# A change to a kernel

A Trainium2 kernel in raw Bass. Each change is traced through the code before it is run; then its result is given, and at the end why.

## The inputs

From the reference program:

~~~python
D_MODEL = 1024
BATCH = 1
SEQ = 256
DEPTH = 2
CHUNK = 64
EPS = 1e-6
N_A = DEPTH // 2
N_B = DEPTH - N_A
A_CHUNK = 128
A_DFF = 2 * D_MODEL
A_GROUPS = 8
A_GROUP_DIM = A_DFF // A_GROUPS
B_HEADS = 16
B_HEAD_DIM = D_MODEL // B_HEADS
N_LEFT_CHUNKS = 8
BAND = (N_LEFT_CHUNKS + 1) * CHUNK
MAX_REL = 256
ATTN_SCALE = B_HEAD_DIM ** -0.5
NEG_INF = -1e30
FFN_HIDDEN = -(-8 * D_MODEL // (3 * 256)) * 256
DEPTH_2 = 1
MEM_LEN = 256
HEAD_DIM = 64
NSA_HEADS = 8
NSA_KV_HEADS = 2
NSA_GROUP = NSA_HEADS // NSA_KV_HEADS
SB_HEADS = 8
MIX_WIDTH = (NSA_HEADS + SB_HEADS) * HEAD_DIM
CMP_LEN = 32
CMP_STRIDE = 16
CMP_HIDDEN = 256
SEL_BLOCK = 64
SEL_TOPK = 16
WINDOW = 512
Q_BLOCK = 128
ROT_DIM = HEAD_DIM // 4
ROPE_THETA = 500000.0
MEM_HEADS = 4
D_FF = 2816
NORM_EPS = 1e-6
NEG = -1e30
FORCE_SCORE = 1e4
KV_W = NSA_KV_HEADS * HEAD_DIM
IN_COLS = sum(IN_SPLITS)
_drawn_inputs = setup_inputs
def setup_inputs(seed=0):
    out = dict(first_inputs(seed))
    for name, value in second_inputs(seed + 1).items():
        if name != "x":
            out[name + "_2"] = value
    return out
def setup_inputs(seed=0):
    import zlib
    import numpy as np
    out = dict(_drawn_inputs(seed))
    spreads = {}
    factors = {'a_sgu_norm': 5.47,
     'kv_norm': 8.0,
     'b_norm': 8.0,
     'b_rel_bias': 5.303,
     'ffn_norm': 2.988,
     'nsa_q_norm_2': 8.0,
     'nsa_kc_norm_2': 8.0,
     'nsa_ks_norm_2': 8.0,
     'nsa_kw_norm_2': 8.0,
     'cmp_pos_k_2': 8.0,
     'cmp_pos_v_2': 3.128,
     'mem_x_norm_2': 8.0,
     'mem_kv_norm_2': 8.0,
     'mem_q_norm_2': 8.0,
     'mem_k_norm_2': 8.0,
     'ffn2_norm_2': 3.257}
    for name, (base, spread) in spreads.items():
        noise = np.random.default_rng([zlib.crc32(name.encode()), seed]).standard_normal(out[name].shape)
        drawn = base * np.exp(spread * noise) if base else spread * noise
        out[name] = __import__('jax').numpy.asarray(drawn.astype(out[name].dtype))
    for name, factor in factors.items():
        out[name] = (out[name] * factor).astype(out[name].dtype)
    return out
~~~

## The kernel

This version passes the check below. Parts that the changes do not touch are left out, as marked.

~~~python
from contextlib import ExitStack
import numpy as np
import concourse.bass as bass
from concourse import mybir
P = 128
F32 = mybir.dt.float32
F32R = mybir.dt.float32r
I32 = mybir.dt.int32
ALU = mybir.AluOpType
ACT = mybir.ActivationFunctionType
AX_X = mybir.AxisListType.X
TOK = 256
TT = TOK // P
D = 1024
KD = D // P
HEAD = 64
# ... lines 17 to 25 left out
B_HEADS = 16
# ... lines 27 to 36 left out
BLK = 512
# ... lines 38 to 57 left out
def build(nc, ins, out):
# ... lines 59 to 138 left out
    def banks(k):
        n_at[0] += k
        return n_at[0] - k
    def splits(k):
        m_at[0] += k
        return banks(k), m_at[0] - k
# ... lines 145 to 154 left out
        return dict(norm=tr, c=c, tr=t, cd=blocks(2), mem=between)
# ... lines 156 to 162 left out
    def banks_list(n):
        return list(range(banks(n), n_at[0]))
    def freed(n):
        before = len([x for x in ACT_FREED if x < n])
        return (s_afree, before + 1) if n in ACT_FREED else (s_tfree, n + 1 - before)
# ... lines 168 to 176 left out
    N_MIX = banks(16)
    M_MIX = m_at[0]
    m_at[0] += 8
    C_WOUT = blocks(2)
    F = [ffn_numbers()]
    T_KV = tile_splits()
    T_Q = tile_splits()
# ... lines 184 to 203 stand in the diff
    F.append(ffn_numbers())
    T_MIX2 = tile_splits()
    C_MIN = blocks(4)
    N_CSEL = banks(1)
    N_SB = [banks(4)]
    N_HEADS = banks(3)
    N_SB.append(banks(4))
    ACT_FREED = [n + h for n in N_SB for h in range(4)]
    C_MKV = blocks(1)
    STEPS2 = [(0, 0, (0, 1, 2, 3)), (0, 1, (0, 1, 2, 3))] + [(1, w, js) for w in range(2) for js in ((0, 1), (2, 3))]
    K_SW = 12
    N_S2, N_P2, T_ON = [], [], []
    N_S2.append(banks(2))
    N_S2.append(banks(2))
    N_P2.append(banks(2))
    N_CHT = banks(1)
    N_S2.append(banks(2))
    N_P2.append(banks(2))
    N_CKV = banks(2)
    N_S2.append(banks(2))
    N_P2.append(banks(2))
# ... lines 225 to 227 left out
    N_P2.append(banks(2))
    N_CP = banks(1)
    N_S2.append(banks(2))
    N_P2.append(banks(2))
    N_CO = banks(2)
    T_ON.append(splits(1))
    N_P2.append(banks(2))
    N_MKT = banks(1)
    T_ON.append(splits(1))
    C_MO = blocks(2)
    K_MATT = 24
    T_MX, N_MQT, N_S3, N_P3, T_MEMO = [splits(2), splits(2)], [], [], [], []
    N_MQT.append(banks(1))
    N_S3.append(banks(2))
    N_P3.append(banks(2))
    N_MQT.append(banks(1))
    N_S3.append(banks(2))
    T_MEMO.append(splits(1))
    N_P3.append(banks(2))
    T_FFN3 = [splits(2)]
    T_MEMO.append(splits(1))
# ... lines 249 to 255 stand in the diff
        def sem(name):
            return ctx.enter_context(nc.semaphore(name))
        acc = [ctx.enter_context(nc.psum_tensor(f"acc{i}", [P, BLK], F32)) for i in range(4)]
        tb = [ctx.enter_context(nc.psum_tensor(f"turn{i}", [P, BLK], F32)) for i in range(4)]
        raw = sb("raw", [P, RAW, UNIT])
# ... lines 261 to 274 left out
        xn = sb("xn", [P, TT, D])
# ... lines 276 to 279 left out
        after = sb("after", [P, P])
# ... lines 281 to 301 left out
        with ExitStack() as s:
# ... lines 303 to 305 left out
            val = sb("val", [P, TT, D], where=s)
            sc1 = sb("sc1", [P, 2, 2, BLK], where=s)
            pt1 = sb("pt1", [P, 2, BLK], where=s)
            mx1 = sb("mx1", [P, 12, 4], where=s)
            nm1 = sb("nm1", [P, 12, 4], where=s)
            sum1 = sb("sum1", [P, TT, B_HEADS], where=s)
            rs1 = sb("rs1", [P, TT, B_HEADS], where=s)
# ... lines 313 to 347 left out
                cmp_hl = [sb(f"cmp_{x}", [P, 2, 16, 32], F32R, where=s2) for x in ("high", "low")]
# ... lines 349 to 386 left out
        s_turned = sem("bank_filled")
        s_thi = sem("turned_high")
        s_tfree = sem("bank_read")
# ... lines 390 to 393 left out
        s_vstat = sem("v_squares")
        s_spr = sem("spatial_scaled")
        s_prod = sem("mixed_ready")
        s_max = sem("score_max")
        s_exp = sem("exp_done")
# ... lines 399 to 404 stand in the diff
        s_mixl = sem("mixer_loads")
        s_meml = sem("memory_loaded")
        s_ang = sem("angles_reduced")
        s_trig = sem("trig_done")
# ... lines 409 to 420 left out
        s_afree = sem("stick_weights")
# ... lines 422 to 441 left out
        def xt_rows(buf, hl, t, q):
            return xt[buf][:, hl, 4 * q:4 * q + 4, t * P:(t + 1) * P]
# ... lines 444 to 448 left out
        def spread(ap, dims):
            return bass.AP(ap.tensor, ap.offset, [list(ap.ap[0])] + dims)
# ... lines 451 to 483 left out
        def _(pool):
            chain = [0]
            def link(i):
                chain[0] += 1
                i.then_inc(s_pch, 1)
                pool.wait_ge(s_pch, chain[0])
# ... lines 490 to 514 left out
            def rsqrt_of(dst, src, n, width, ready, value, done):
                pool.wait_ge(ready, value)
# ... lines 517 to 565 left out
            pool.wait_ge(s_read, F[0]["cd"] + 2)
            table = ins["b_rel_bias"]
            pool.dma_start(rel[:], bass.AP(table.tensor, 2 * TOK + 1 - 384, [[1, P], [2 * TOK + 1, B_HEADS], [1, TOK]])
                           ).then_inc(s_stage, 16)
            pool.wait_ge(s_stage, 16)
# ... lines 571 to 576 stand in the diff
            pool.dma_start(xn[:], ins["mem_2"][0].rearrange("(t p) d -> p t d", p=P)).then_inc(s_meml, 16)
            for i, name in enumerate(("mem_q_norm_2", "mem_k_norm_2")):
                pool.dma_start(mgain[:, i], across(ins[name], HEAD)).then_inc(s_meml, 16)
            row_rsqrts(2)
            load_gain(G_FINAL)
            load_gain(G_FFN2)
            row_rsqrts(4)
            load_gain(G_MIX)
# ... lines 585 to 587 left out
            for i, v in enumerate(THETA ** (-np.arange(0, ROT, 2, dtype=np.float32) / np.float32(ROT))):
                link(nc.gpsimd.memset(freq[:, i:i + 1], float(np.float32(v))))
            link(nc.gpsimd.memset(posi[:], 0))
            for i, name in enumerate(("nsa_q_norm_2", "nsa_ks_norm_2", "nsa_kw_norm_2", "nsa_kc_norm_2")):
                pool.dma_start(gain12[:, i, :], across(ins[name], HEAD)).then_inc(s_mixl, 16)
            for i, x in enumerate("kv"):
# ... lines 594 to 607 left out
        def _(act):
            done = [0]
            def split_to(n):
                for u in range(done[0], min(n, N_UNITS)):
# ... lines 612 to 615 left out
                    nc.scalar.activation(w_hi[:, u % RING, 0:kt * w], raw[:, u % RAW, 0:kt * w],
                                         ACT.Copy).then_inc(s_hi, 1)
                done[0] = max(done[0], n)
            def squares(r, t, src, ready, value, plain=None):
                act.wait_ge(ready, value)
# ... lines 621 to 625 left out
            def high(n, dst):
                act.wait_ge(s_turned, n + 1)
                src = tb[n % 4][:]
                if len(dst.shape) == 3:
                    src = src.rearrange("p (k n) -> p k n", k=dst.shape[1])
                nc.scalar.activation(dst, src, ACT.Copy).then_inc(s_thi, 1)
# ... lines 632 to 643 left out
            def ffn(f):
                u0, c0, tr = U_FFN[f][0], F[f]["c"], F[f]["tr"]
                for b in range(FFN_NB):
# ... lines 647 to 649 left out
                    if b == 0:
                        act.wait_ge(s_rstd, RSQRTS.index((R_FFN[f], 1)) + 1)
# ... lines 652 to 665 left out
            def high_half(u, i):
                half = slice(i * UNIT // 2, (i + 1) * UNIT // 2)
                nc.scalar.activation(w_hi[:, u, half], raw[:, u % RAW, half], ACT.Copy).then_inc((s_phi, s_hi)[i], 1)
# ... lines 669 to 701 left out
            norm_stage(R_FFN0, 0, C_WOUT, F[0]["norm"], U_WOUT + 8)
            ffn(0)
            norm_stage(R_KV, 1, F[0]["cd"], T_KV, U_V)
            def read_values(b):
                act.wait_ge(s_used, U_V + 2 * b + 2)
                for t in range(TT):
                    last = nc.scalar.activation(val[:, t, b * BLK:(b + 1) * BLK], acc[2 * ((C_V + b) % 2) + t][:],
                                                ACT.Copy)
                last.then_inc(s_read, 1)
            def read_kq(i):
                act.wait_ge(s_used, U_KQ + i + 1)
                dst = (kt_, qt)[i % 2][:, 2 * (i // 2):2 * (i // 2) + 2, :].rearrange("p k n -> p (k n)")
                nc.scalar.activation(dst, acc[2 - 2 * (i % 2)][:], ACT.Copy).then_inc(s_kq, 1)
            def exps(i):
                g, t, js = STEPS1[i]
                nk = keys_of(t)
                for half in range(2):
                    act.wait_ge(s_max, 2 * i + half + 1)
                    for e, j in enumerate(js):
                        seg = sc1[:, i % 2, half, e * nk:(e + 1) * nk]
# ... lines 722 to 729 stand in the diff
                high_rows(T_Q, 1, t)
            split_to(U_KQ + 2)
            read_values(1)
            split_to(U_KQ + 4)
            read_kq(0)
# ... lines 735 to 739 left out
            split_to(U_KQ + 7)
            read_kq(3)
            split_to(U_KQ + 8)
            exps(1)
            read_kq(4)
# ... lines 745 to 753 stand in the diff
            read_kq(7)
# ... lines 755 to 760 stand in the diff
            high_rows(F[1]["norm"], 0, 0)
            split_to(U_O + 6)
            squares(R_FFN1, 0, X, s_row, 3, squares_out[:])
            split_to(U_O + 8)
            high_rows(F[1]["norm"], 0, 1)
# ... lines 766 to 772 left out
            high_rows(F[2]["norm"], 0, 0)
# ... lines 774 to 776 left out
            high_rows(F[2]["norm"], 0, 1)
# ... lines 778 to 785 left out
            def read_sqk(b, i):
                act.wait_ge(s_used, U_SQK[b] + i + 1)
                dst = (sqt, skt)[i][:, 2 * b:2 * b + 2, :].rearrange("p k n -> p (k n)")
                nc.scalar.activation(dst, acc[2 * i][:], ACT.Copy).then_inc(s_kq, 1)
            def stick_logs(b):
                if b:
                    act.wait_ge(s_sbpv, b)
                for h in range(4):
                    n = N_SB[b] + h
                    act.wait_ge(s_turned, n + 1)
                    nc.scalar.activation(stick[:, h, :], tb[n % 4][:, 0:384], ACT.Softplus, scale=SCALE).then_inc(s_sp, 1)
            def stick_weights(b):
                for h in range(4):
                    act.wait_ge(s_tri, 4 * b + h + 1)
                    nc.scalar.activation(stick[:, h, :], tb[(N_SB[b] + h) % 4][:, 0:384], ACT.Exp,
                                         scale=SCALE).then_inc(s_afree, 1)
            def stick_high(b):
                act.wait_ge(s_used, U_SQK[1] + 2)
                act.wait_ge(s_sbpv, b + 1)
                nc.scalar.activation(pair(xt_hl(0), 0, 4 + 2 * b), acc[(3, 1)[b]][:], ACT.Copy).then_inc(s_sbhi, 1)
            def exps2(i):
                t, w, js = STEPS2[i]
                nk = keys_of(t)
                for g in range(2):
# ... lines 810 to 815 left out
                    last.then_inc(s_afree, 1)
            def exps3(t):
                for half in range(2):
# ... lines 819 to 825 left out
                    last.then_inc(s_afree, 1)
            def high_memo(t):
                n = T_MEMO[t][0]
                act.wait_ge(s_turned, n + 1)
                nc.scalar.activation(xt[0][:, 0, 0:2, t * P:(t + 1) * P],
                                     tb[n % 4][:, 0:256].rearrange("p (k n) -> p k n", k=2), ACT.Copy).then_inc(s_thi, 1)
            split_to(U_MIN + 6)
            act.wait_ge(s_built, 3)
            nc.scalar.activation(ident_r[:], ident[:], ACT.Copy).then_inc(s_masks, 1)
            nc.scalar.activation(unseen_r[:], unseen[:], ACT.Copy).then_inc(s_masks, 1)
            nc.scalar.activation(ahead_r[:], ahead[:], ACT.Copy).then_inc(s_masks, 1)
# ... lines 837 to 850 left out
            nc.scalar.activation(cmp_hl[0][:], cmp_g, ACT.Copy).then_inc(s_chi, 1)
# ... lines 852 to 910 left out
        def _(dve):
# ... lines 912 to 914 left out
            def link(i):
                chain[0] += 1
                i.then_inc(s_dch, 1)
                dve.wait_ge(s_dch, chain[0])
            def split_to(n):
                for u in range(done[0], min(n, N_UNITS)):
                    kt, w, _ = units[u]
                    dve.wait_ge(s_hi, u + 1)
                    V.tensor_tensor(w_lo[:, u % RING, 0:kt * w], raw[:, u % RAW, 0:kt * w],
                                    w_hi[:, u % RING, 0:kt * w].bitcast(F32), ALU.subtract).then_inc(s_lo, 1)
                done[0] = max(done[0], n)
            def low(n, m, dst, hi):
                dve.wait_ge(s_thi, m + 1)
                src = tb[n % 4][:]
                if len(dst.shape) == 3:
                    src = src.rearrange("p (k n) -> p k n", k=dst.shape[1])
                V.tensor_tensor(dst, src, hi.bitcast(F32), ALU.subtract).then_inc(s_tfree, 1)
# ... lines 932 to 936 left out
            def scaled(src, r, g, t, dst=None, done=None):
                dve.wait_ge(s_rstd, RSQRTS.index((r, t)) + 1)
# ... lines 939 to 942 left out
            def gained(g, t, ready, value):
                dve.wait_ge(ready, value)
                dve.wait_ge(s_gain[g % 2], 16 * (g // 2 + g % 2))
                V.tensor_tensor(xn[:, t, :], X[:, t, :], gain_rows[:, g % 2, :], ALU.mult).then_inc(s_xn, 1)
# ... lines 947 to 1000 left out
            def copy_bank(n, dst, cols=BLK):
                dve.wait_ge(s_turned, n + 1)
                V.tensor_copy(dst, tb[n % 4][:, 0:cols]).then_inc(s_tfree, 1)
            def first_gained(t):
                dve.wait_ge(s_x[t], 16)
                for i in range(2):
                    dve.wait_ge(s_gainp, i + 1)
                    half = slice(i * BLK, (i + 1) * BLK)
                    V.tensor_tensor(xn[:, t, half], X[:, t, half], acc[2 * i + 1][:], ALU.mult).then_inc((s_xh, s_xn)[i], 1)
# ... lines 1010 to 1024 left out
            def mix_steps(b):
                for pos in MIX_AT.get(b, ()):
                    what, gp, i = MIX_ORDER[pos]
                    n = N_MIX + pos
                    if what == "mix":
                        dve.wait_ge(s_turned, n + 1)
                        V.tensor_tensor(mixed[:], tb[n % 4][:], sgu_gain[:, gp * BLK:(gp + 1) * BLK],
                                        ALU.mult).then_inc(s_tfree, 1)
                        dve.wait_ge(s_tfree, n + 1)
# ... lines 1034 to 1060 left out
            norm_stage(0, C_WOUT, U_WOUT + 7, None, R_FFN0, G_FFN0, F[0]["norm"])
# ... lines 1062 to 1065 left out
            def rel_bias(t, half, js, nk):
                first = rel[:, 2 * js[0] + half, 0:nk]
                return bass.AP(first.tensor, first.offset + nk - 1, [list(first.ap[0]), [2 * TOK, len(js)], [-1, nk]])
            def shift(i):
                g, t, js = STEPS1[i]
                nk, nh = keys_of(t), len(js)
                for half in range(2):
                    n = N_S1[i] + half
                    dve.wait_ge(s_turned, n + 1)
                    s3 = sc1[:, i % 2, half, :].rearrange("p (h k) -> p h k", h=nh)
                    V.scalar_tensor_tensor(s3, tb[n % 4][:].rearrange("p (h k) -> p h k", h=nh), SCALE,
                                           rel_bias(t, half, js, nk), ALU.mult, ALU.add).then_inc(s_tfree, 1)
                    dve.wait_ge(s_tfree, n + 1)
                    link(V.tensor_reduce(mx1[:, 2 * i + half, 0:nh], s3, AX_X, ALU.max))
                    V.tensor_scalar(nm1[:, 2 * i + half, 0:nh], mx1[:, 2 * i + half, 0:nh], -1.0, None,
                                    ALU.mult).then_inc(s_max, 1)
            def shares(i):
                for half in range(2):
# ... lines 1084 to 1099 stand in the diff
            split_to(U_KQ + 6)
            dve.wait_ge(s_rel, 1)
            shift(0)
            shares(0)
# ... lines 1104 to 1113 stand in the diff
            low_out(1, 0)
            shares(3)
            split_to(U_O + 3)
            low_out(0, 0)
# ... lines 1118 to 1125 stand in the diff
            low_out(0, 1)
            residual(2, C_O, U_O + 3, 0)
            gained(G_FFN1, 0, s_row, 3)
            split_to(U_O + 5)
            low_rows(F[1]["norm"], 0, 0)
# ... lines 1131 to 1134 left out
            low_rows(F[1]["norm"], 0, 1)
# ... lines 1136 to 1141 left out
            low_rows(F[2]["norm"], 0, 0)
# ... lines 1143 to 1188 left out
            dve.wait_ge(*freed(N_CSEL))
            for i in range(2):
                for g in range(2):
                    V.tensor_tensor(cmp_g[:, i, :, 16 * g:16 * g + N_CMP],
                                    spread(cmp_a[:, i, g, :], [[1, 16], [8, N_CMP]]),
                                    spread(pe_t[:, i, :], [[1, 16], [0, N_CMP]]), ALU.add).then_inc(s_cg, 1)
# ... lines 1195 to 1212 left out
            V.tensor_tensor(cmp_hl[1][:], cmp_g, cmp_hl[0][:].bitcast(F32), ALU.subtract).then_inc(s_clo, 1)
# ... lines 1214 to 1229 left out
            def stick_low(b):
                dve.wait_ge(s_sbhi, b + 1)
                V.tensor_tensor(pair(xt_hl(0), 1, 4 + 2 * b), acc[(3, 1)[b]][:], pair(xt_hl(0), 0, 4 + 2 * b).bitcast(F32),
                                ALU.subtract).then_inc(s_sbo, 1)
            split_to(U_MIN + 15)
            for i in range(2):
                dve.wait_ge(s_turned, N_HEADS + i + 1)
                dst = z[:, :, 2 * i * P:2 * (i + 1) * P].rearrange("p t (j n) -> p j t n", j=2)
                V.tensor_copy(dst, tb[(N_HEADS + i) % 4][:].rearrange("p (j t n) -> p j t n", j=2, t=2)
                              ).then_inc(s_tfree, 1)
# ... lines 1240 to 1243 left out
            def turned_hidden():
                dve.wait_ge(s_turned, N_CHT + 1)
# ... lines 1246 to 1252 left out
                last.then_inc(s_tfree, 1)
# ... lines 1254 to 1259 left out
            def compressed_heads():
                n = N_CKV
                dve.wait_ge(s_turned, n + 1)
                V.tensor_copy(kcn[:, 2, :], tb[n % 4][0:32, 0:HEAD]).then_inc(s_tfree, 1)
                dve.wait_ge(*freed(n))
                link(V.tensor_tensor(kcn[:, 0, :], kcn[:, 2, :], kcn[:, 2, :], ALU.mult))
                V.tensor_reduce(hss[0:32, 24:25], kcn[:, 0, :], AX_X, ALU.add).then_inc(s_hsq, 1)
                dve.wait_ge(s_turned, n + 2)
                V.tensor_tensor(vbd[:], spread(tb[(n + 1) % 4][:], [[0, 8], [1, HEAD]]),
                                spread(heads_of[:], [[1, 8], [0, HEAD]]), ALU.mult).then_inc(s_tfree, 1)
# ... lines 1270 to 1276 left out
            def compressed_scores():
                for g in range(2):
                    n = N_CS + g
                    dve.wait_ge(s_turned, n + 1)
                    V.tensor_tensor(shares[:, :, g],
                                    tb[n % 4][:, 0:P].rearrange("p (t j n) -> p t j n", t=2, j=4),
                                    spread(cmp_add[:], [[16, 2], [0, 4], [1, 16]]), ALU.add).then_inc(s_tfree, 1)
                dve.wait_ge(*freed(N_CS + 1))
                link(V.tensor_reduce(cmx[:], rows, AX_X, ALU.max))
                V.tensor_tensor(rows, rows, spread(cmx[:], [[1, 16], [0, 16]]), ALU.subtract).then_inc(s_cmx, 1)
            def compressed_shares():
                dve.wait_ge(s_cexp, 1)
                for g in range(2):
                    p4 = shares[:, :, g]
                    V.tensor_tensor(p4, p4, spread(cmp_keep[:], [[16, 2], [0, 4], [1, 16]]), ALU.mult).then_inc(s_cp, 1)
# ... lines 1292 to 1299 left out
            def compressed_out():
                for t in range(TT):
                    n = N_CO + t
                    dve.wait_ge(s_turned, n + 1)
                    V.tensor_tensor(heads3(on[:, t, :]), heads3(tb[n % 4][:]), per_head(wgt[:, 0, t, :]), ALU.mult
                                    ).then_inc(s_tfree, 1)
            def largest(n, nh, mx, nm):
                dve.wait_ge(s_turned, n + 1)
# ... lines 1308 to 1313 left out
            def shares2(i):
                for g in range(2):
                    if i:
                        dve.wait_ge(s_pv, K_SW + 2 * i - 1 + g)
                    copy_bank(N_P2[i] + g, pt2[:, g, :])
            def part_out(w, t):
# ... lines 1320 to 1322 left out
                dve.wait_ge(s_pv, K_SW + 2 * last_step + 2)
                V.tensor_tensor(heads3(xn[:, t, w * BLK:(w + 1) * BLK]), heads3(acc[1 + 2 * w][:]),
                                per_head(wgt[:, w + 1, t, :]), ALU.mult).then_inc(s_swr, 1)
            def sum_out(t):
                dve.wait_ge(*freed(N_CO + t))
                dve.wait_ge(s_swr, 2 * t + 2)
                link(V.tensor_tensor(on[:, t, :], on[:, t, :], xn[:, t, 0:BLK], ALU.add))
                V.tensor_tensor(on[:, t, :], on[:, t, :], xn[:, t, BLK:D], ALU.add).then_inc(s_o, 1)
            def low_on(t):
                low(T_ON[t][0], T_ON[t][1], xt_rows(0, 1, t, 0), xt_rows(0, 0, t, 0))
            def memory_keys():
# ... lines 1334 to 1339 left out
                V.tensor_tensor(heads, heads, spread(mrs[:, 8:16], [[4, TT], [1, 4], [0, HEAD]]), ALU.mult).then_inc(s_mq, 1)
# ... lines 1341 to 1346 left out
            def query_squares(t):
# ... lines 1348 to 1351 left out
                dve.wait_ge(s_rstd, RSQRTS.index((R_MEMX, t)) + 1)
                V.scalar_tensor_tensor(sums, sums, rx, spread(rx, [[0, 4]]), ALU.mult, ALU.mult).then_inc(s_hsq, 1)
# ... lines 1354 to 1358 left out
            def turned_queries(t):
                n = N_MQT[t]
                dve.wait_ge(s_turned, n + 1)
                V.tensor_copy(mqt[:, 0:2, t * P:(t + 1) * P], tb[n % 4][:, 0:256].rearrange("p (k n) -> p k n", k=2)
                              ).then_inc(s_tfree, 1)
            def shift3(t):
                for half in range(2):
                    n = N_S3[t] + half
                    mx = mx3[:, 2 * t + half, 0:2]
                    dve.wait_ge(s_turned, n + 1)
# ... lines 1369 to 1376 left out
            def memory_out(t):
                link(V.reciprocal(rs3[:, t, :], sum3[:, t, :]))
                dve.wait_ge(s_pv, K_MATT + 2 * t + 2)
                V.tensor_tensor(xn[:, t, 0:256].rearrange("p (h d) -> p h d", d=HEAD),
                                acc[2 + t][:, 0:256].rearrange("p (h d) -> p h d", d=HEAD),
                                spread(rs3[:, t, :], [[1, 4], [0, HEAD]]), ALU.mult).then_inc(s_o, 1)
            def low_memo(t):
# ... lines 1384 to 1386 left out
                V.tensor_tensor(lo, tb[n % 4][:, 0:256].rearrange("p (k n) -> p k n", k=2), hi.bitcast(F32),
                                ALU.subtract).then_inc(s_tfree, 1)
# ... lines 1389 to 1455 left out
        def _(pe):
            mm = nc.tensor.matmul
            def take(n):
                if n >= 4:
                    pe.wait_ge(*freed(n - 4))
                return tb[n % 4]
            def turn(n, sources, before=None):
                b = take(n)
                for i, src in enumerate(sources):
                    last = nc.tensor.transpose(b[:, i * P:(i + 1) * P], src, ident[:])
                    if i == 0 and before:
                        last.then_inc(before, 1)
                last.then_inc(s_turned, 1)
# ... lines 1469 to 1489 left out
            def by_columns_start(u0, c, src, tr, hooks={}, first_half=None):
                for t in range(TT):
                    tok = slice(t * P, (t + 1) * P)
                    if not (first_half and t == 0):
                        pe.wait_ge(*freed(tr[t][0] + 1))
                    for i in range(4):
# ... lines 1496 to 1498 left out
                        if t == 0 and first_half:
                            first_half(i)
                            pe.wait_ge(*freed(tr[t][0] + i % 2))
# ... lines 1502 to 1556 left out
            def ffn(f, g, tail, hooks={}, late=False):
# ... lines 1558 to 1570 left out
                by_rows_all(ud, FFN_NB, F[f]["cd"], ht_hl, lambda i: pe.wait_ge(*freed(tr[i][0])),
                            lambda: turn_hidden(FFN_NB - 1), tail)
            def mix_steps(b):
                for pos in MIX_AT.get(b, ()):
# ... lines 1575 to 1577 left out
                    if what == "mix":
# ... lines 1579 to 1582 left out
                        last.then_inc(s_turned, 1)
# ... lines 1584 to 1601 left out
            def mixed_turned(i):
                pe.wait_ge(*freed(N_MIX + MIX_ORDER.index(("tr", i // 2, i % 2))))
# ... lines 1604 to 1619 left out
            def scores(i):
                g, t, js = STEPS1[i]
                nk = keys_of(t)
                pe.wait_ge(s_kq, 4 * (g + 1) - 2 * (i % 3 == 0))
                banks2 = [take(N_S1[i] + half) for half in range(2)]
                for e, j in enumerate(js):
                    for half in range(2):
                        rows = slice(HEAD * half, HEAD * half + HEAD)
                        last = mm(banks2[half][:, e * nk:(e + 1) * nk], qt[rows, j, t * P:(t + 1) * P], kt_[rows, j, 0:nk],
                                  start=True, stop=True)
                        if e == len(js) - 1:
                            last.then_inc(s_turned, 1)
            def turn_shares(i):
                for half in range(2):
                    pe.wait_ge(s_exp, 2 * i + half + 1)
                    turn(N_P1[i] + half, [sc1[:, i % 2, half, e * P:(e + 1) * P] for e in range(4)])
            def values(i):
                g, t, js = STEPS1[i]
                nk = keys_of(t)
                if i in (3, 5):
# ... lines 1640 to 1655 stand in the diff
                    if k % 4 == 2 and between:
                        between()
                    pe.wait_ge(s_lo, u + 1)
                    last = product(acc[2 * ((C_O + half) % 2) + t][:], [xt[0][:, hl, k, t * P:(t + 1) * P] for hl in range(2)],
                                   weights(u, k % 2, D, half * BLK, BLK), k == 0, k == KD - 1)
                    if (t, half) == (1, C_O % 2) and k % 2 == 1:
                        last.then_inc(s_used, 1)
                return last
# ... lines 1664 to 1667 left out
            pe.wait_ge(*freed(T_Q[1][0] + 1))
# ... lines 1669 to 1676 left out
            values(0)
            kq_tile(4, 0)
            scores(1)
            kq_tile(4, 1)
            kq_tile(5, 0)
# ... lines 1682 to 1715 stand in the diff
            turn_rows(F[1]["norm"], G_FFN1, 0)
            out_tile(1, near, 1)
            ffn(1, G_FFN1, lambda: turn_rows(F[2]["norm"], G_FFN2, 0), late=True)
            ffn(2, G_FFN2, lambda: turn_rows(T_MIX2, G_MIX, 0))
            by_columns_start(U_MIN, C_MIN, xt_hl(0), T_MIX2, {(0, 3): lambda: turn_rows(T_MIX2, G_MIX, 1)})
            def sqk_tile(b, i, e):
# ... lines 1722 to 1724 left out
                for k in range(KD):
                    last = product(acc[2 * i][:, e * TOK:(e + 1) * TOK], weights(u, k, 256, e * P, P),
# ... lines 1727 to 1729 left out
            def compressed_inputs():
# ... lines 1731 to 1739 left out
                last.then_inc(s_turned, 1)
            def stick_group(j, two, stop):
                diagonal = spread(unseen_r[:], [[0, 2], [1, P]])
                for c0, n, k0 in ((0, TOK, 0), (TOK, P, P)):
                    for half in range(2):
                        rows = slice(HEAD * half, HEAD * half + HEAD)
                        mm(two[half][:, c0:c0 + n], skt[rows, j, k0:k0 + P], sqt[rows, j, TOK - n:TOK],
                           start=k0 == 0, stop=False)
                return [mm(bank[:].rearrange("p (a n) -> p a n", a=2)[:, :, 0:P], ident_r[:], diagonal, start=False, stop=stop)
                        for bank in two]
            def stick_scores(b):
                pe.wait_ge(s_masks, 3)
                for j in range(2):
                    two = [take(N_SB[b] + 2 * j + half) for half in range(2)]
                    for last in stick_group(2 * b + j, two, True):
                        last.then_inc(s_turned, 1)
            def stick_sums(b, j):
                two = [tb[(N_SB[b] + 2 * j + half) % 4] for half in range(2)]
                pe.wait_ge(s_sp, 4 * b + 2 * j + 2)
                stick_group(2 * b + j, two, False)
                for half in range(2):
                    h = 2 * j + half
                    mm(two[half][:, 0:384], upto[:], stick[:, h, :], start=False, stop=False)
# ... lines 1763 to 1769 stand in the diff
                    mm(o[:, c0:c0 + TOK], z[:, 0, v0:v0 + HEAD], stick[:, h, 0:TOK], start=True, stop=False)
                    last = mm(o[:, c0 + P:c0 + TOK], z[:, 1, v0:v0 + HEAD], stick[:, h, TOK:384], start=False, stop=True)
                last.then_inc(s_sbpv, 1)
            def compressed_unit(n):
                i, l0 = n // 2, 8 * (n % 2)
                pe.wait_ge(s_lo, U_CMP + n + 1)
                for l in range(l0, l0 + 8):
                    last = product(acc[0][0:32, i * CMP_HID:(i + 1) * CMP_HID], [x[:, i, l, :] for x in cmp_hl],
                                   weights(U_CMP + n, l % 8, CMP_HID), l == 0, l == 15)
                last.then_inc(s_used, 1)
            def memory_product(i, t):
                pe.wait_ge(s_lo, U_MKV + i + 1)
                for k in range(KD):
                    last = product(acc[2 - 2 * t][:, i * 256:(i + 1) * 256],
# ... lines 1784 to 1787 left out
            def turned_hidden():
# ... lines 1789 to 1793 left out
                last.then_inc(s_turned, 1)
            def compressed_heads():
                pe.wait_ge(*freed(N_CHT))
# ... lines 1797 to 1799 left out
                last.then_inc(s_turned, 1)
# ... lines 1801 to 1803 left out
                last.then_inc(s_turned, 1)
            def compressed_keys():
                pe.wait_ge(s_ckn, 1)
                b = take(N_CKT)
                nc.tensor.transpose(b[:, 0:32], kcn[:, 0:2, :], ident[0:32, 0:32]).then_inc(s_turned, 1)
            def compressed_scores():
                pe.wait_ge(*freed(N_CKT))
                for g in range(2):
# ... lines 1812 to 1818 left out
                    last.then_inc(s_turned, 1)
            def compressed_shares():
# ... lines 1821 to 1825 left out
                last.then_inc(s_turned, 1)
            def compressed_out():
                pe.wait_ge(*freed(N_CP))
                for t in range(TT):
                    b = take(N_CO + t)
                    last = mm(b[:], cmp_st[:, t * P:(t + 1) * P], vbd[:].rearrange("p h d -> p (h d)"), start=True, stop=True)
                    last.then_inc(s_turned, 1)
            def scores2(i):
                t, w, js = STEPS2[i]
                nk, nh = keys_of(t), len(js)
# ... lines 1836 to 1841 left out
                for bank in banks2:
                    mm(bank[:].rearrange("p (h k) -> p h k", h=nh)[:, :, nk - P:nk], ident_r[:],
                       spread(ahead_r[:], [[0, nh], [1, P]]), start=False, stop=True).then_inc(s_turned, 1)
            def turn_shares2(i):
                for g in range(2):
                    pe.wait_ge(*freed(N_S2[i] + g))
                    turn(N_P2[i] + g, [sc2[:, i % 2, g, e * P:(e + 1) * P] for e in range(4)])
            def values2(i):
                t, w, js = STEPS2[i]
                nk = keys_of(t)
                if t == 1 and js[0] == 0:
                    pe.wait_ge(s_swr, w + 1)
                for g in range(2):
                    pe.wait_ge(*freed(N_P2[i] + g))
# ... lines 1856 to 1862 left out
                    last.then_inc(s_pv, 1)
            def turn_on(t):
                pe.wait_ge(s_o, 5 + t)
# ... lines 1866 to 1943 left out
            pe.wait_ge(*freed(T_ON[0][0]))
# ... lines 1945 to 1950 left out
            def memory_query(t):
                pe.wait_ge(s_lo, U_MQ + 1)
                pe.wait_ge(*freed(T_MX[t][0] + 1))
# ... lines 1954 to 1961 left out
            def memory_scores(t):
                pe.wait_ge(*freed(N_MQT[t]))
                two = [take(N_S3[t] + half) for half in range(2)]
                for j in range(2):
                    for half in range(2):
# ... lines 1967 to 1969 left out
                        if j == 1:
                            last.then_inc(s_turned, 1)
            def memory_turn(t):
                for half in range(2):
                    pe.wait_ge(*freed(N_S3[t] + half))
                    turn(N_P3[t] + half, [sc3[:, t, half, e * P:(e + 1) * P] for e in range(4)])
            def memory_values(t):
                for half in range(2):
                    pe.wait_ge(*freed(N_P3[t] + half))
# ... lines 1979 to 1983 left out
                    last.then_inc(s_pv, 1)
            def turn_memo(t):
                pe.wait_ge(s_o, 7 + t)
                turn(T_MEMO[t][0], [xn[:, t, k * P:(k + 1) * P] for k in range(2)])
            def memo_tile(t):
                pe.wait_ge(s_lo, U_MEMO + 1)
                pe.wait_ge(*freed(T_MEMO[t][0]))
# ... lines 1991 to 2000 left out
            pe.wait_ge(*freed(T_ON[1][0]))
# ... lines 2002 to 2046 left out
~~~

## The check

Each version is built for the chip and then run in the instruction-level simulator with its race detector on. The run must end, and the outputs must be finite and agree with the reference within bounds. A version can fail by a data race, a semaphore race, a deadlock, NaN or inf, wrong values, a read of memory that it has not written, or a refusal by the build. The simulator fills memory that was never written with NaN and refuses most reads of bytes that still belong to an earlier tile.

## Change 1, to the kernel above

~~~diff
--- before.py
+++ after.py
@@ -184,20 +184,23 @@
     C_V = blocks(2)
     STEPS1 = [(g, t, [4 * g + j for j in js]) for g in range(2)
               for t, js in ((1, (0, 1)), (1, (2, 3)), (0, (0, 1, 2, 3)))]
-    N_S1, N_P1, T_O = [], [], {}
-    for i in range(3):
+    N_S1, N_P1, N_R1 = [], [], {}
+    OUT_AT = [(1, 0), (0, 0), (1, 1), (0, 1)]
+    for i in range(2):
         N_S1.append(banks(2))
         N_P1.append(banks(2))
     N_S1.append(banks(2))
-    T_O[1, 0] = splits(1)
+    N_R1[1, 0] = banks(1)
     N_P1.append(banks(2))
-    T_O[0, 0] = splits(1)
+    N_S1.append(banks(2))
+    N_R1[0, 0] = banks(1)
+    N_P1.append(banks(2))
     for i in (4, 5):
         N_S1.append(banks(2))
-    for i in (4, 5):
-        N_P1.append(banks(2))
-    T_O[1, 1] = splits(1)
-    T_O[0, 1] = splits(1)
+    N_P1.append(banks(2))
+    N_R1[1, 1] = banks(1)
+    N_P1.append(banks(2))
+    N_R1[0, 1] = banks(1)
     C_O = blocks(2)
     F.append(ffn_numbers(True))
     T_MEM = F[1]["mem"]
@@ -249,7 +252,7 @@
     T_FFN3.append(splits(2))
     C_MEMO = blocks(2)
     F.append(ffn_numbers(tr=T_FFN3))
-    ACT_FREED += [n + g for n in N_S2 + N_S3 for g in range(2)]
+    ACT_FREED += [n + g for n in N_S2 + N_S3 for g in range(2)] + list(N_R1.values())
     with ExitStack() as ctx:
         def sb(name, shape, dt=F32, where=ctx):
             return where.enter_context(nc.sbuf_tensor(name, shape, dt))
@@ -399,6 +402,10 @@
         s_pv = sem("pv_done")
         s_kq = sem("keys_queries_read")
         s_o = sem("attn_out")
+        s_rs = sem("attn_sums_inverted")
+        s_wide = sem("attn_sums_spread")
+        s_ohi = sem("attn_out_high")
+        s_olo = sem("attn_out_low")
         s_xs = sem("x_scaled")
         s_stage = sem("stage_loads")
         s_rel = sem("rel_masked")
@@ -571,6 +578,10 @@
             nc.gpsimd.memset(rel[0:HEAD, :, 0:HEAD], NEG).then_inc(s_rel, 1)
             pool.wait_ge(s_rel, 1)
             load_gain(G_FFN1)
+            for i, (t, g) in enumerate(OUT_AT):
+                pool.wait_ge(s_rs, i + 1)
+                nc.gpsimd.tensor_copy(xn[:, t, g * BLK:(g + 1) * BLK].rearrange("p (h d) -> p h d", d=HEAD),
+                                      spread(rs1[:, t, 8 * g:8 * g + 8], [[1, 8], [0, HEAD]])).then_inc(s_wide, 1)
             row_rsqrts(2)
             load_gain(G_MEMKV)
             pool.wait_ge(s_tfree, F[1]["norm"][1][0] + 2)
@@ -722,8 +733,14 @@
                         last = nc.scalar.activation(seg, seg, ACT.Exp, bias=nm1[:, 2 * i + half, e:e + 1],
                                                     accum_out=sum1[:, t, 2 * j + half:2 * j + half + 1])
                     last.then_inc(s_exp, 1)
+            def read_sums(t, g):
+                n = N_R1[t, g]
+                act.wait_ge(s_turned, n + 1)
+                nc.scalar.activation(xn[:, t, g * BLK:(g + 1) * BLK], tb[n % 4][:], ACT.Copy).then_inc(s_afree, 1)
             def high_out(t, g):
-                high(T_O[t, g][0], xt_rows(0, 0, t, g))
+                act.wait_ge(s_o, OUT_AT.index((t, g)) + 1)
+                nc.scalar.activation(xt_rows(0, 0, t, g), xn[:, t, g * BLK:(g + 1) * BLK].rearrange("p (k n) -> p k n", k=4),
+                                     ACT.Copy).then_inc(s_ohi, 1)
             split_to(U_KQ + 1)
             read_values(0)
             for t in range(TT):
@@ -745,9 +762,11 @@
             split_to(U_O + 1)
             exps(2)
             read_kq(5)
+            read_sums(1, 0)
             split_to(U_O + 2)
             exps(3)
             read_kq(6)
+            read_sums(0, 0)
             high_out(1, 0)
             split_to(U_O + 3)
             high_out(0, 0)
@@ -755,6 +774,8 @@
             split_to(U_O + 4)
             exps(4)
             exps(5)
+            read_sums(1, 1)
+            read_sums(0, 1)
             high_out(1, 1)
             high_out(0, 1)
             split_to(U_O + 5)
@@ -1084,16 +1105,18 @@
                     if i:
                         dve.wait_ge(s_pv, 2 * i - 1 + half)
                     copy_bank(N_P1[i] + half, pt1[:, half, :])
+            def sums_inverted(t, g):
+                dve.wait_ge(s_exp, 2 * (3 * g + 3 - t))
+                V.reciprocal(rs1[:, t, 8 * g:8 * g + 8], sum1[:, t, 8 * g:8 * g + 8]).then_inc(s_rs, 1)
             def heads_out(t, g):
-                rs = rs1[:, t, 8 * g:8 * g + 8]
-                dve.wait_ge(s_exp, 2 * (3 * g + 3 - t))
-                link(V.reciprocal(rs, sum1[:, t, 8 * g:8 * g + 8]))
+                dve.wait_ge(*freed(N_R1[t, g]))
                 dve.wait_ge(s_pv, 2 * (3 * g + 3 - t))
-                V.tensor_tensor(xn[:, t, g * BLK:(g + 1) * BLK].rearrange("p (h d) -> p h d", d=HEAD),
-                                acc[2 * t + 1][:].rearrange("p (h d) -> p h d", d=HEAD),
-                                spread(rs, [[1, 8], [0, HEAD]]), ALU.mult).then_inc(s_o, 1)
+                both = xn[:, t, g * BLK:(g + 1) * BLK]
+                V.tensor_tensor(both, acc[2 * t + 1][:], both, ALU.mult).then_inc(s_o, 1)
             def low_out(t, g):
-                low(T_O[t, g][0], T_O[t, g][1], xt_rows(0, 1, t, g), xt_rows(0, 0, t, g))
+                dve.wait_ge(s_ohi, OUT_AT.index((t, g)) + 1)
+                V.tensor_tensor(xt_rows(0, 1, t, g), xn[:, t, g * BLK:(g + 1) * BLK].rearrange("p (k n) -> p k n", k=4),
+                                xt_rows(0, 0, t, g).bitcast(F32), ALU.subtract).then_inc(s_olo, 1)
             split_to(U_KQ + 1)
             for t in range(TT):
                 low_rows(T_Q, 1, t)
@@ -1104,10 +1127,12 @@
             split_to(U_KQ + 8)
             shift(1)
             shares(1)
+            sums_inverted(1, 0)
             shift(2)
             split_to(U_O + 1)
             heads_out(1, 0)
             shares(2)
+            sums_inverted(0, 0)
             shift(3)
             split_to(U_O + 2)
             heads_out(0, 0)
@@ -1118,8 +1143,10 @@
             shift(4)
             shift(5)
             shares(4)
+            sums_inverted(1, 1)
             heads_out(1, 1)
             shares(5)
+            sums_inverted(0, 1)
             split_to(U_O + 4)
             low_out(1, 1)
             heads_out(0, 1)
@@ -1640,16 +1667,20 @@
                     pe.wait_ge(s_o, 2 - t)
                 for half in range(2):
                     pe.wait_ge(*freed(N_P1[i] + half))
-                    for e, j in enumerate(js):
-                        h = 2 * j + half
-                        for kk in range(t + 1):
-                            last = mm(acc[2 * t + 1][:, (h % 8) * HEAD:(h % 8 + 1) * HEAD],
-                                      pt1[:, half, e * nk + kk * P:e * nk + (kk + 1) * P],
-                                      val[:, kk, h * HEAD:(h + 1) * HEAD], start=kk == 0, stop=kk == t)
-                    last.then_inc(s_pv, 1)
-            def turn_heads_out(t, g, ready):
-                pe.wait_ge(s_o, ready)
-                turn(T_O[t, g][0], [xn[:, t, k * P:(k + 1) * P] for k in range(4 * g, 4 * g + 4)])
+                for e, j in enumerate(js):
+                    for kk in range(t + 1):
+                        for half in range(2):
+                            h = 2 * j + half
+                            last = mm(acc[2 * t + 1][HEAD * half:HEAD * half + HEAD, (j % 4) * P:(j % 4 + 1) * P],
+                                      val[:, kk, h * HEAD:(h + 1) * HEAD],
+                                      pt1[:, half, e * nk + kk * P:e * nk + (kk + 1) * P], start=kk == 0, stop=kk == t)
+                            if e == len(js) - 1 and kk == t:
+                                last.then_inc(s_pv, 1)
+            def turn_sums(t, g):
+                pe.wait_ge(s_wide, OUT_AT.index((t, g)) + 1)
+                turn(N_R1[t, g], [xn[:, t, k * P:(k + 1) * P] for k in range(4 * g, 4 * g + 4)])
+            def out_ready(t, g):
+                pe.wait_ge(s_olo, OUT_AT.index((t, g)) + 1)
             def out_tile(t, half, g, between=None):
                 for k in range(4 * g, 4 * g + 4):
                     u = U_O + k // 2
@@ -1682,34 +1713,35 @@
             turn_shares(1)
             scores(2)
             kq_tile(5, 1)
+            turn_sums(1, 0)
             values(1)
             kq_tile(6, 0)
             turn_shares(2)
             scores(3)
             kq_tile(6, 1)
+            turn_sums(0, 0)
             values(2)
-            turn_heads_out(1, 0, 1)
             kq_tile(7, 0)
             turn_shares(3)
-            turn_heads_out(0, 0, 2)
             kq_tile(7, 1)
             values(3)
             scores(4)
-            pe.wait_ge(*freed(T_O[0, 0][0]))
             pe.wait_ge(s_kq, 8)
+            out_ready(0, 0)
             near, far = C_O % 2, 1 - C_O % 2
             out_tile(0, far, 0, lambda: scores(5))
             out_tile(0, near, 0)
             turn_shares(4)
+            turn_sums(1, 1)
             values(4)
             turn_shares(5)
+            turn_sums(0, 1)
             pe.wait_ge(s_o, 3)
             out_tile(1, far, 0)
-            turn_heads_out(1, 1, 3)
             values(5)
-            pe.wait_ge(*freed(T_O[1, 1][0]))
-            out_tile(1, far, 1, lambda: turn_heads_out(0, 1, 4))
-            pe.wait_ge(*freed(T_O[0, 1][0]))
+            out_ready(1, 1)
+            out_tile(1, far, 1)
+            out_ready(0, 1)
             out_tile(0, near, 1)
             out_tile(0, far, 1).then_inc(s_half, 1)
             out_tile(1, near, 0)
@@ -1763,7 +1795,7 @@
                     mm(two[half][:, P:TOK], after[:], stick[:, h, TOK:384], start=False, stop=True).then_inc(s_tri, 1)
             def stick_values(b):
                 for h in range(4):
-                    pe.wait_ge(s_afree, 4 * b + h + 1)
+                    pe.wait_ge(*freed(N_SB[b] + h))
                     half, c0 = h % 2, (h // 2) * TOK
                     v0 = AT_SV + (4 * b + h) * HEAD
                     o = acc[(3, 1)[b]][HEAD * half:HEAD * half + HEAD, :]
~~~

### Trace

1. Hunks in diff order.
 - Numbering: `T_O` splits become single banks `N_R1`. The new order is S0 P0 S1 P1 S2 R(1,0) P2 S3 R(0,0) P3 S4 S5 P4 R(1,1) P5 R(0,1).
 - `ACT_FREED` gains the four `N_R1` banks.
 - Semaphores `s_rs`, `s_wide`, `s_ohi`, `s_olo` are added.
 - Pool: four `tensor_copy` spreads of `rs1` into `xn`.
 - ACT: `read_sums` copies a bank into `xn` and increments `s_afree`; `high_out` reads `xn` instead of a bank. Four `read_sums` calls are placed.
 - DVE: `sums_inverted` is added; `heads_out` multiplies `acc[2t+1]` by `xn`; `low_out` reads `xn`. Four calls are placed.
 - PE: `values` swaps its operands and writes [64, 128] blocks; `turn_sums` and `out_ready` are added; `turn_heads_out` goes.
 - PE call order changes, and `stick_values` waits on `freed(N_SB[b] + h)`.

2. Does the numbering match PE order? PE issues scores(2), turn_sums(1,0), turn_shares(2), scores(3), turn_sums(0,0), turn_shares(3), scores(4), scores(5) as `between`, turn_shares(4), turn_sums(1,1), turn_shares(5), turn_sums(0,1). That is the numbering, and the total stays 12 + 12 + 4 = 28 banks. The `m` counter loses four splits, and `high`/`low` are no longer called for these four, so the `s_thi` numbers agree.

3. Layout of `values`. The output is `acc[2t+1][64*half : +64, (j%4)*128 : +128]`, lhsT is val [128 keys, 64], rhs is pt1 [128 keys, 128 tokens]. The result is [64, 128], inside one 2 KiB bank. Could the interleaved halves clear each other's written-bits? The Trainium skill's PSUM page says a first matmul clears the bank only in the quadrants it writes. Half 0 writes partitions 0-63 and half 1 writes 64-127, so they are independent. Within one half, each column block runs kk = 0 then kk = t before the next e begins, so a later clear meets only finished sums. `s_pv` gets two increments per call, at kk == t of the last e, as before.

4. Layout of the factor. Pool writes rs[tok, h] over 64 columns for each of 8 heads. The transpose of chunk j puts it at partition 64*half + d, column (j%4)*128 + tok, exactly where `acc` holds that head. `xt_rows(0, hl, t, g)` is [P, 4, 128] and the `xn` view is `"p (k n) -> p k n", k=4`, so the shapes match.

5. Who orders the `xn` accesses for (1,0)? DVE `sums_inverted` waits `s_exp` >= 2*(0+3-1) = 4. Pool waits `s_rs` >= 1 and increments `s_wide`. PE waits `s_wide` >= 1 and increments `s_turned`. ACT waits for that before overwriting `xn`. DVE `heads_out` then waits `freed(N_R1)` and `s_pv` >= 4. The chain is complete. Pool touches only SBUF, DVE has one PSUM input, and ACT reads PSUM into SBUF, so all operands are legal.

6. Could `high_out(1, 0)` overwrite `xt[0]` while kq tiles still read it? The removed wait was on T_O's transpose, issued after `kq_tile(6, 1)`. ACT now first runs `read_sums(0, 0)`, whose `s_turned` wait covers a transpose also issued after `kq_tile(6, 1)`. Matmuls complete in program order, so the same point is covered.

7. Bank release up to scores(3). Let a = `N_S1[0]`: P1[0] = a+2, S1[1] = a+4, P1[1] = a+6, S1[2] = a+8, R(1,0) = a+10, P1[2] = a+11, S1[3] = a+13, R(0,0) = a+15. `take(a+10)` needs bank a+6, released by shares(1). `take(a+11)` and `take(a+12)` need a+7 and a+8, from shares(1) and shift(2). scores(3) needs a+9, and a+10 through `freed` on `s_afree` >= 1, which `read_sums(1, 0)` gives. DVE reaches heads_out(1,0) after shift(2), so ACT can run exps(2) and that read first. Everything to here proceeds.

8. Do the direct `s_tfree` waits fit the new split of releases? `shift` is untouched and reads:
 `n = N_S1[i] + half` ... `.then_inc(s_tfree, 1)` then `dve.wait_ge(s_tfree, n + 1)`.
 This literal is right only if every bank 0..n is released on `s_tfree`.
 - shift(0), half 0: n = a. The earlier banks give a increments, its own makes a+1, and the wait is a+1. Passes.
 - shift(2), half 1: n = a+9. R(1,0) is later, so the count is a+10 and the wait is a+10. Passes.
 - shift(3), half 0: n = a+13. Banks 0..a+13 are a+14 banks, but bank a+10 was released on `s_afree`. The count after its own increment is a+13, while the wait asks a+14.

9. Can another increment supply the missing one? `freed` in this version itself gives (s_tfree, n + 1 - 1) = a+13 for that bank, confirming the count. The printed `s_tfree` increments are all on DVE, in its own order: `low`, `copy_bank`, `shift` and the like. The next would be half 1 of shift(3), behind the blocked wait. ACT's new releases go to `s_afree`. A surplus on `s_tfree` would also have emptied this same wait's purpose in shift(0), where it guards the reduction's read of `sc1`. The earlier release sites are partly left out, but the mix step's `dve.wait_ge(s_tfree, n + 1)` uses the same exact count.

10. Consequence. DVE stops before `s_max` reaches 7. ACT's exps(3) waits `s_max` >= 2*3+1 = 7 and stops. PE's `turn_shares(3)` waits `s_exp` >= 7 and stops. Pool waits `s_rs` >= 3, which DVE never sends.

11. Remaining places. shift(4) and shift(5) would be short by two. Pool's `pool.wait_ge(s_tfree, F[1]["norm"][1][0] + 2)` also ignores the four moved banks and would be met late if at all. `stick_values` was converted to `freed`, which adds the four earlier `s_afree` releases correctly. `out_ready` follows the `s_olo` order (1,0), (0,0), (1,1), (0,1), matching `OUT_AT`.

12. Weighing. The dataflow and the orderings before shift(3) close, with no race found on the printed lines. The stale literal in `shift` is unsatisfiable on every schedule, since the engine waits for its own later increment. The forecast is a hang in shift(3), before any output is written.

Verdict before the run: it deadlocks (chance of passing: 3 in 100).

### Result

The version deadlocked.

~~~text
DeadlockException: Deadlock detected!
simulate(): machine quiescent with 26 timeline(s) still parked — deadlock:
  core 0 I-1219: parked on SemWait { wait: SyncWait { sync_type: semaphore, id: 133, ant_name: Some("score_max"), wait_mode: sem_ge_imm, wait_value: Some(7), wait_reg: None }, receive_overhead_ns: 8 }
  core 0 I-222: parked on SemWait { wait: SyncWait { sync_type: semaphore, id: 116, ant_name: Some("weights_low"), wait_mode: sem_ge_imm, wait_value: Some(71), wait_reg: None }, receive_overhead_ns: 0 }
  core 0 I-2494: parked on SemWait { wait: SyncWait { sync_type: semaphore, id: 125, ant_name: Some("bank_read"), wait_mode: sem_ge_imm, wait_value: Some(57), wait_reg: None }, receive_overhead_ns: 7 }
[cut]
~~~

## Trying a fix

Step 8 found it: `bank_read` 57 fits its a+14 in `shift(3)`, giving a = 43, with 56 reachable; `score_max` 7 is step 10's `exps(3)`. The message is cut. `freed(n)` supplies the right count; Pool's `s_tfree` literal from step 11 needs `freed` too.

~~~diff
--- before.py
+++ after.py
@@ -585,5 +585,5 @@
             row_rsqrts(2)
             load_gain(G_MEMKV)
-            pool.wait_ge(s_tfree, F[1]["norm"][1][0] + 2)
+            pool.wait_ge(*freed(F[1]["norm"][1][0] + 1))
             pool.dma_start(xn[:], ins["mem_2"][0].rearrange("(t p) d -> p t d", p=P)).then_inc(s_meml, 16)
             for i, name in enumerate(("mem_q_norm_2", "mem_k_norm_2")):
@@ -1097,5 +1097,5 @@
                     V.scalar_tensor_tensor(s3, tb[n % 4][:].rearrange("p (h k) -> p h k", h=nh), SCALE,
                                            rel_bias(t, half, js, nk), ALU.mult, ALU.add).then_inc(s_tfree, 1)
-                    dve.wait_ge(s_tfree, n + 1)
+                    dve.wait_ge(*freed(n))
                     link(V.tensor_reduce(mx1[:, 2 * i + half, 0:nh], s3, AX_X, ALU.max))
                     V.tensor_scalar(nm1[:, 2 * i + half, 0:nh], mx1[:, 2 * i + half, 0:nh], -1.0, None,
~~~

Both waits now subtract the banks that ACT releases: one for `shift(3)`, two for `shift(4)` and `shift(5)`, four for Pool's wait. Each remains an exact count, so the reduction still follows its own scores. The printed order of PE, ACT, DVE and Pool then closes through `heads_out(0, 1)`. A literal count on left-out lines, or a race that the hang hid, is the remaining risk; a pass is likelier. Chance of passing: 80 in 100.

The patched version passed the check.

The run bears out the recount in `shift`: with both literals replaced the check passes, though the patched version was not run on a chip. The patch cures the fault. Each new wait asks for the exact count, so it adds no order and gives up no overlap or part of the change. No run tested the Pool hunk alone, so its need is not shown by a run. The printed lines show no other place to mend.

## Why change 1 failed

The deciding rule comes from the code: a wait needs a count that the increments ordered before it, or free to come, can reach. In the original kernel `low` released the `T_O` banks on `s_tfree`, so there the literal in `shift` was exact. A chip would hang too, since the Trainium skill's page on debugging hangs lists unsatisfiable semaphore waits as a cause.

The trace in hindsight. The forecast of a hang in `shift(3)` was right. Step 8 decided it, with `shift(0)` and `shift(2)` correctly shown to pass, and step 10 gave the value of `s_max` at which the run stopped. Step 9 partly rests on left-out release sites, and step 6 on the unprinted body of `kq_tile`; the hang settles the first doubt, and the pass of the patched version supports the second. Step 11's second fault, Pool's literal count, is four too high because four earlier banks moved; the patched version mends it. Step 11's "short by two" for `shift(4)` and `shift(5)` also holds, since both moved banks a+10 and a+15 precede `N_S1[4]` = a+18.

To carry over. When a change moves some bank releases from one counting semaphore to another, recount every wait on either semaphore whose count is written out rather than taken from `freed`, including waits in functions that the diff leaves alone. Start with the first such wait after the first moved bank.
